# A change to a kernel

A Trainium2 kernel in raw Bass. Each change is traced through the code before it is run; then its result is given, and at the end why.

## The inputs

From the reference program:

~~~python
D_MODEL = 1024
BATCH = 1
SEQ = 256
DEPTH = 2
GRID_W = 64
CTX_LEN = 256
EPS = 1e-6
F32 = jnp.float32
MLA_HEADS = 4
MLA_Q_RANK = 256
MLA_KV_RANK = 128
MLA_NOPE = 64
MLA_ROPE = 32
MLA_V = 64
MLA_QK = MLA_NOPE + MLA_ROPE
Q_BLOCK = 128
ROPE_BASE = 10000.0
HG_HEADS = 4
HG_DK = 64
HG_DV = 64
ML_HEADS = 4
ML_DK = 64
ML_DV = 64
RT_HEADS = 4
RT_DK = 64
RT_DV = 64
CHUNK = 64
N_BRANCH = 4
BRANCH_W = 256
D_FF = 4 * D_MODEL
IN_SIZES = (
    MLA_Q_RANK, MLA_KV_RANK, MLA_ROPE,
    HG_HEADS * HG_DK, HG_HEADS * HG_DV, HG_HEADS * HG_DK, HG_HEADS * HG_DK, HG_HEADS * HG_DV,
    ML_HEADS * ML_DK, ML_HEADS * ML_DK, ML_HEADS * ML_DV, ML_HEADS * ML_DV, 4 * ML_HEADS,
    RT_HEADS * RT_DK, RT_HEADS * RT_DK, RT_HEADS * RT_DV, RT_HEADS * RT_DV,
    N_BRANCH * D_MODEL,
)
IN_WIDTH = sum(IN_SIZES)
kernel_name = 'hybrid_mla_hgrn2_mlstm_retention_dit'
~~~

The reference program's inputs, by name, type and shape:

~~~text
x: float32 [1, 256, 1024]
c: float32 [1, 1024]
ctx: float32 [1, 256, 1024]
c_ctx: float32 [1024]
w_mod: float32 [2, 1024, 6144]
b_mod: float32 [2, 6144]
norm1_g: float32 [2, 1024]
norm2_g: float32 [2, 1024]
w_in: float32 [2, 1024, 7856]
mla_qa_g: float32 [2, 256]
mla_kva_g: float32 [2, 128]
w_uq: float32 [2, 256, 384]
w_ukv: float32 [2, 128, 512]
mla_qn_g: float32 [2, 96]
mla_kn_g: float32 [2, 96]
hg_lb_raw: float32 [2, 256]
hg_norm_g: float32 [2, 64]
ml_gate_b: float32 [2, 16]
ml_norm_g: float32 [2, 64]
rt_decay_logit: float32 [2, 2, 4]
rt_norm_g: float32 [2, 64]
w_branch: float32 [2, 4, 256, 1024]
w_out: float32 [2, 1024, 1024]
w_ff1: float32 [2, 1024, 4096]
w_ff2: float32 [2, 4096, 1024]
~~~

## The kernel

This version passes the check below. Parts that the changes do not touch are left out, as marked.

~~~python
from contextlib import ExitStack
import concourse.bass as bass
from concourse import mybir
ALU = mybir.AluOpType
ACT = mybir.ActivationFunctionType
F32 = mybir.dt.float32
F32R = mybir.dt.float32r
BF16 = mybir.dt.bfloat16
U16 = mybir.dt.uint16
AX_X = mybir.AxisListType.X
P = 128
D = 1024
KD = D // P
LAT = 256
# ... lines 15 to 42 left out
    def up(self, event):
        self.count += 1
        self.events[event] = self.count
        return self.sem, 1
    def at(self, event):
        return self.sem, self.reached.get(event, 1)
def extra(l, stage, i):
    if l:
        return []
    if stage == "ff":
        return [("mod",) + DOTS[i - 1]] if 0 < i <= len(DOTS) else []
    if stage == "in":
        return [("mod", 0, 12 + IN_EXTRA.index(i))] if i in IN_EXTRA else []
# ... lines 56 to 132 left out
def build(nc, io, reached):
    with ExitStack() as ctx:
# ... lines 135 to 250 left out
        LE = [unit(36 + 3 * d, 3).rearrange("p (s t) -> p s t", s=6) for d in range(2)]
# ... lines 252 to 258 left out
        GP = sb("GP", 256)[:, :].rearrange("p (s g) -> p s g", s=4)
# ... lines 260 to 282 left out
        product = signal("product")
# ... lines 284 to 300 left out
        s_dot = signal("modulation_products")
# ... lines 302 to 315 left out
        s_la = signal("mlstm_scalar")
        s_lv = signal("mlstm_vector")
# ... lines 318 to 346 left out
        def sources(key):
            kind, l = key[0], key[1]
            if kind == "mod" and key[1:] in MIXER_DOTS + DOTS:
                n = (MIXER_DOTS + DOTS).index(key[1:])
                return [(0, 2048, io["w_mod_rows"][:, n * 2048:(n + 1) * 2048])]
            if kind == "mod":
# ... lines 353 to 386 left out
        def read(eng, name):
            eng.wait_ge(*product.at(name))
            return bank_of(name)
        def freed(name, sig, event):
            new_frees[name] = (sig, event)
# ... lines 392 to 399 left out
        def _(pe):
# ... lines 401 to 694 left out
            def hgrn_far(l):
# ... lines 696 to 698 left out
                for s in range(2):
                    for n in range(2):
                        for h, ps in enumerate(outs):
                            d = (h + n + s) % 2
                            if n:
                                pe.wait_ge(*product.at(("far", l, s, h)))
                            last = scores(ps[:, s * 256:(s + 1) * 256], d, h, LAT + s * P, P, query(d, h, 0, LAT), n == 0, n == 1)
                            if n == 0:
                                last.then_inc(*product.up(("far", l, s, h)))
# ... lines 708 to 755 left out
            def mlstm_turn(l):
                for r, src in enumerate((GP, FP)):
# ... lines 758 to 762 left out
            def mlstm_scores(l, h):
                near, far = [slice(64 * x, 64 * x + 64) for x in (h % 2, 1 - h % 2)]
                j = h // 2
                if h == 0:
                    pe.wait_ge(*s_la.at(("swapped", l)))
                pair = [bank(("lqk", l, h, b)) for b in range(2)]
                for i in range(2):
                    s = slice(i * P, (i + 1) * P)
                    for ps, k, q in ((pair[0], LK[near, j, s], LQ[near, j, 0:LAT]), (pair[1], LK2[far, j, s], LQ2[far, j, :])):
# ... lines 772 to 781 left out
            def mlstm(l):
# ... lines 783 to 789 left out
                for h in range(HEADS):
                    for d in range(2):
                        ps = bank(("lM", l, h, d))
                        one = tab("ident")[32 * d:32 * d + 4, 32 * d + h:32 * d + h + 1].broadcast_to([4, P])
                        pe.matmul(ps[:, 0:nt], one, LMAX[32 * d:32 * d + 4, 0:nt],
                                  start=True, stop=True).then_inc(*product.up(("lM", l, h, d)))
# ... lines 796 to 800 left out
            def mlstm_values(l, h):
                for d in range(2):
                    ps = bank(("lo", l, h, d))
                    pe.wait_ge(*s_lv.at(("prob", l, h, d)))
                    for g in range(2 if l == 0 else 1):
                        for i in range(2):
# ... lines 807 to 811 left out
                            for n, (b, s) in enumerate(blocks):
                                last = pe.matmul(o, LE[d][:, b, i * P:(i + 1) * P], LV[:, s, h, :],
                                                 start=(n == 0), stop=(n == len(blocks) - 1))
                    last.then_inc(*product.up(("lo", l, h, d)))
# ... lines 816 to 919 left out
            def mla_weights(l, t):
                s0 = first_key(t)
                for h in range(HEADS):
                    pe.wait_ge(*s_aa.at(("exp", l, t, h)))
# ... lines 924 to 1064 left out
        def _(sp):
            def load(n):
                key = plan[n]
                if n >= SLOTS and blocks_last:
# ... lines 1069 to 1071 left out
                    if before[0] == "mod" and before[1:] in MIXER_DOTS + DOTS:
                        user = s_dot
# ... lines 1074 to 1105 left out
            for n in range(3, len(plan)):
# ... lines 1107 to 1119 left out
                if plan[n] == ("gate", 0, MLA, 3):
                    for b in (18, 19):
                        sp.wait_ge(*s_dot.at(("mod", 0, b - 2)))
# ... lines 1123 to 1145 left out
        def _(act):
            def square(l, w, k):
# ... lines 1148 to 1150 left out
                if l > 0 or w > 0:
                    x = (l if w else l - 1, 0 if w else 1, k)
                    if k == KD - 1:
                        for s in range(n // LAT):
                            a = slice(s * LAT, (s + 1) * LAT)
                            act.wait_ge(*s_x.at(("x", *x) if (s + 1) * LAT == n else ("first", *x)))
                            act.activation(ACC[:, k, a], X[:, k, a], ACT.Square, scale=D ** -0.5)\
# ... lines 1158 to 1160 left out
                act.activation(ACC[:, k, 0:n], X[:, k, 0:n], ACT.Square, scale=D ** -0.5)\
                    .then_inc(*s_sq.up(("sq", l, w, k)))
            def norm(l, w):
# ... lines 1164 to 1178 left out
                for s in range(1 if l == 0 and w == 0 else n // LAT):
# ... lines 1180 to 1183 left out
                    act.activation(r, ps[:, 0:a.stop - a.start], ACT.Ln, bias=tab("eps")).then_inc(*s_sq.up(("ln", l, w, s)))
                    act.wait_ge(*s_sq.at(("ln", l, w, s)))
                    act.activation(r, r, ACT.Exp, scale=-0.5).then_inc(*s_sq.up(("rt", l, w, s)))
# ... lines 1187 to 1191 left out
                for k in range(KD):
                    for s in range(n // LAT):
# ... lines 1194 to 1198 left out
                        last = act.activation(high[:, k, a], raw[:, k, a], ACT.Identity, bias=shift[:, k, s:s + 1])
# ... lines 1200 to 1226 left out
            def part_high(l, part):
# ... lines 1228 to 1230 left out
                if (l, part) == (1, PARTED[1]):
                    act.wait_ge(*s_dot.at(("mod",) + DOTS[-1]))
# ... lines 1233 to 1272 left out
            def merged_high(l, ks):
                nt = T if l == 0 else LAT
                for k in ks:
                    act.wait_ge(*s_ma.at(("acc", l, MLA, k)))
                    act.activation(A_HI[:, k, 0:nt], ACC[:, k, 0:nt], ACT.Copy, scale=0.5).then_inc(*s_mh.up(("a", l, k)))
# ... lines 1278 to 1298 left out
            def evac(l, name, j):
                nt = T if l == 0 else LAT
                key = (name, l, j)
                if name in ("hff", "hfb"):
                    ps = read(act, key)
                    keys, r = (EARLY, FW) if name == "hff" else (LATE, BW)
                    for i in range(2):
                        src = ps[64 * i:64 * i + 64, :]
                        act.activation(keys[r, 2 * j + i, :], src, ACT.Sigmoid, scale=-1.0)
# ... lines 1308 to 1322 left out
                elif name == "mk":
                    ps = read(act, key)
                    last = act.activation(LK[:, j, :], ps[:, :], ACT.Copy, scale=HD ** -0.5)
# ... lines 1326 to 1351 left out
            def branch_features(n, l):
                nt = T if l == 0 else LAT
                for j in range(2):
                    ps = read(act, ("o", n, l, j))
                    act.activation(SQ[:, j, 0:nt], ps[:, 0:nt], ACT.Square, scale=HD ** -0.5)\
# ... lines 1357 to 1359 left out
                for j in range(2):
                    ps = read(act, ("os", n, l, j))
                    freed(("os", n, l, j), "branch_raw", ("oln", n, l, j))
                    act.activation(RS[:, j, 0:nt], ps[:, 0:nt], ACT.Ln, bias=tab("eps")).then_inc(*s_oa.up(("oln", n, l, j)))
                for j in range(2):
                    act.wait_ge(*s_oa.at(("oln", n, l, j)))
                    act.activation(RS[:, j, 0:nt], RS[:, j, 0:nt], ACT.Exp, scale=-0.5).then_inc(*s_oa.up(("ort", n, l, j)))
            def branch_tokens(l):
                rounds = range(2 if l == 0 else 1)
                act.wait_ge(*s_lp.at(("add", l, HEADS - 1)))
                for g in rounds:
                    src = LOT[:, 2 * g:2 * g + 2, :, :].rearrange("p s h f -> p (s h f)")
                    act.activation(SQ[:, g, :], src, ACT.Square).then_inc(*s_oa.up(("osq", ML, l, g)))
                retention_decay(l, 0)
                retention_decay(l, 1)
                act.preload_act_table(ACT.Sqrt)
                for g in rounds:
                    act.wait_ge(*s_ov.at(("sum", ML, l, g)))
                    act.activation(broot[:, g, :], bsum[:, g, :], ACT.Sqrt, bias=tab("eps"), scale=1.0 / HD)\
                        .then_inc(*s_oa.up(("ort", ML, l, g)))
            def gate(l, n, m):
                nt = T if l == 0 else LAT
                ps = read(act, ("gt", l, n, m))
                freed(("gt", l, n, m), "merge_gate", ("sg", l, n, m))
                i = MERGES.index((l, n, m))
                if i >= 3:
                    before = MERGES[i - 3]
                    act.wait_ge(*(s_mv.at(("mp", *before)) if before[1] == HG else s_ma.at(("acc", *before))))
                act.activation(SG[:, i % 3, 0:nt], ps[:, 0:nt], ACT.Tanh, scale=0.5).then_inc(*s_sg.up(("sg", l, n, m)))
            def merge(l, n, ms=range(KD), parts=True, ahead=()):
                for m in ms:
                    gate_first = n == ML and m == 0
                    if m % 2 == 0 and not gate_first and parts:
                        part_high(l, next_part(("gate", n, m // 2)))
                    if m not in ahead:
                        gate(l, n, m)
                    if gate_first:
                        part_high(l, next_part(("gate", n, m // 2)))
                    if n == MLA and m >= 2:
                        merged_high(l, [m - 2])
            def log_sigmoid_parts(a, b, src):
                act.activation(a, src, ACT.Abs).then_inc(*s_la.up(("ls", "abs", act_step[0])))
                act.wait_ge(*s_la.at(("ls", "abs", act_step[0])))
                act.activation(a, a, ACT.Exp, scale=-1.0).then_inc(*s_la.up(("ls", "exp", act_step[0])))
                act.wait_ge(*s_la.at(("ls", "exp", act_step[0])))
                last = act.activation(b, a, ACT.Ln, bias=1.0)
                act_step[0] += 1
                return last
            act_step = [0]
            def mlstm_gates(l):
                act.wait_ge(*s_pv.at(("mg", l, 0)))
                f = gates.rearrange("p s (d x h) -> p s d x h", d=2, x=2)[:, :, :, 1, :]
                act.wait_ge(*s_lv.at(("fcopy", l)))
                log_sigmoid_parts(gtmp, gtmp2, logf).then_inc(*s_la.up(("ln1p", l)))
            def swap_halves(l):
                act.wait_ge(*s_pa.at(("mk", l, 1)))
                for o, i in ((LQ2, LQ[:, :, 0:LAT]), (LK2, LK[:, :, LAT:T])):
                    for x in range(2):
                        a, b = slice(64 * x, 64 * x + 64), slice(64 - 64 * x, P - 64 * x)
                        last = act.activation(o[a], i[b], ACT.Copy)
                last.then_inc(*s_la.up(("swapped", l)))
            def mlstm(l):
                nt = T if l == 0 else LAT
                nb = 6 if l == 0 else 4
                ps = read(act, ("lm", l))
                freed(("lm", l), "mlstm_scalar", ("em", l))
                act.activation(EMT[:, 0:nt // P, :], ps[:, 0:nt // 2].rearrange("p (s g) -> p s g", g=64), ACT.Exp,
                               scale=-1.0).then_inc(*s_la.up(("em", l)))
# ... lines 1428 to 1435 stand in the diff
                    act.wait_ge(*s_rv.at(("deccopy", l)))
                    log_sigmoid_parts(sm[:, 16 + 8 * l:24 + 8 * l], sm[:, 32 + 8 * l:40 + 8 * l], sm[:, 8 * l:8 * l + 8])\
                        .then_inc(*s_la.up(("rln", l)))
            def retention_decay(l, h):
                if h == 0:
                    act.wait_ge(s_rtab.sem, 16 * (l + 1))
                    act.wait_ge(*s_rv.at(("lgam", l)))
                for d, (far, e) in enumerate(((RADF, RD[h]), (RADB, RDB))):
                    if h and d:
                        act.wait_ge(*s_rp.at(("d", l, h - 1)))
                    act.activation(e, far, ACT.Exp, scale=lgam(l, d, h)).then_inc(*s_ra.up(("e", l, h, d)))
            def mla_keys(l):
                act.wait_ge(*s_og.at(("og", HG, l, 1)))
                ps = read(act, ("kv", l, 0))
                act.activation(AKV, ps[:, :], ACT.Copy).then_inc(*s_aa.up(("kvc", l)))
                freed(("kv", l, 0), "mla_scalar", ("kvsq", l))
                act.activation(SQ[:, 0, :], ps[:, :], ACT.Square).then_inc(*s_aa.up(("kvsq", l)))
            def mla_latents(l):
                nt = T if l == 0 else LAT
                last_round = 1 if l == 0 else 0
                for j in range(2):
                    ps = read(act, ("ql", l, j))
                    act.activation(AQL[:, j, 0:nt], ps[:, 0:nt], ACT.Copy).then_inc(*s_aa.up(("qlc", l, j)))
                    if j:
                        act.wait_ge(*product.at(("ot", ML, l, 0)))
                    freed(("ql", l, j), "mla_scalar", ("qlsq", l, j))
                    act.activation(QL_SQ[j][:, 0:nt], ps[:, 0:nt], ACT.Square).then_inc(*s_aa.up(("qlsq", l, j)))
                act.wait_ge(*s_og.at(("og", ML, l, last_round)))
                merge(l, ML, [0])
                act.preload_act_table(ACT.Sqrt)
                ps = read(act, ("kvs", l))
                freed(("kvs", l), "mla_scalar", ("kvrt", l))
                act.activation(aroot[:, 0:4], ps[:, 0:4], ACT.Sqrt, bias=tab("eps"), scale=1.0 / 128)\
                    .then_inc(*s_aa.up(("kvrt", l)))
                ps = read(act, ("qls", l))
                freed(("qls", l), "mla_scalar", ("qlrt", l))
                act.activation(aroot[:, 4:4 + nt // P], ps[:, 0:nt // P], ACT.Sqrt, bias=tab("eps"), scale=1.0 / 256)\
                    .then_inc(*s_aa.up(("qlrt", l)))
                retention_decay(l, 2)
            def mla_head_norms(l):
                nt = T if l == 0 else LAT
                merge(l, ML, [1])
                for x, bs in enumerate((range(3), (2, 0, 1))):
                    n = nt if x == 0 else T
                    for b in bs:
                        if (x, b) == (1, 2):
                            act.wait_ge(*s_aa.at(("krope", l)))
                            src = KROPE
                        else:
                            act.wait_ge(*s_av.at((("aqc", "akc")[x], l, b)))
                            src = (AQ, AK)[x][:, b, 0:n]
                        act.activation(ASQ[x][b][:, 0:n], src, ACT.Square, scale=QK ** -0.5)\
                            .then_inc(*s_aa.up(("hsq", l, x, b)))
                retention_decay(l, 3)
                merge(l, ML, [2])
                act.preload_act_table_set("natural_log_exp_and_others")
                for x in range(2):
                    n = nt if x == 0 else T
                    ps = read(act, ("ahs", l, x))
                    freed(("ahs", l, x), "mla_scalar", ("hln", l, x))
                    r = ASQ[x][1][:, 0:n]
                    act.activation(r, ps[:, 0:n], ACT.Ln, bias=tab("eps")).then_inc(*s_aa.up(("hln", l, x)))
                    act.wait_ge(*s_aa.at(("hln", l, x)))
                    act.activation(r, r, ACT.Exp, scale=-0.5).then_inc(*s_aa.up(("hrt", l, x)))
                merge(l, ML, [3, 4])
            def mla_exp(l, t):
                g, i = divmod(t, 2)
                w = T - P * first_key(t)
                for h in range(HEADS):
                    act.wait_ge(*s_av.at(("nmax", l, t, h // 2)))
                    ps = bank_of(("as", l, t, h))
                    freed(("as", l, t, h), "mla_scalar", ("exp", l, t, h))
# ... lines 1508 to 1510 left out
                    act.activation(AP_[h][:, 0:w], ps[:, 0:w], ACT.Exp, bias=sm[:, c:c + 1], scale=QK ** -0.5,
                                   accum_out=asum[:, g, 4 * i + h:4 * i + h + 1]).then_inc(*s_aa.up(("exp", l, t, h)))
# ... lines 1513 to 1624 left out
        def _(dve):
            def norm(l, w):
# ... lines 1627 to 1645 left out
                for k in range(KD):
# ... lines 1647 to 1652 left out
                    for s in range(n // LAT):
# ... lines 1654 to 1658 left out
                        last = dve.scalar_tensor_tensor(out=raw[:, k, a], in0=X[:, k, a], scalar=coefv[:, l, w, k, s:s + 1],
                                                        in1=RS[:, 0, a], op0=ALU.mult, op1=ALU.mult)
# ... lines 1661 to 1683 left out
            def part_low(l, part, halves=range(2)):
                i = place[part_key(l, part)]
                raw = ring[:, (i % SLOTS) * SLOT:(i % SLOTS + 1) * SLOT]
                hi, lo = high_of(part), low_of(l, part)
                a, b = IN_COLS[part[1]] if part[0] == "in" else (0, 256)
                h = KD * (b - a) // 2
                for x in halves:
                    c = slice(h * x, h * (x + 1))
                    dve.wait_ge(*s_mh.at(("w", l, part, x)))
                    dve.tensor_tensor(lo[:, c], raw[:, c], hi[:, c], ALU.subtract).then_inc(*s_ml.up(("w", l, part, x)))
# ... lines 1694 to 1711 left out
            def merged_low(l, ks):
                nt = T if l == 0 else LAT
                for k in ks:
                    dve.wait_ge(*s_mh.at(("a", l, k)))
                    dve.scalar_tensor_tensor(out=A_LO[:, k, 0:nt], in0=ACC[:, k, 0:nt], scalar=0.5, in1=A_HI[:, k, 0:nt],
                                             op0=ALU.mult, op1=ALU.subtract)\
                        .then_inc(*s_ml.up(("a", l, k)))
            def split_low(l, f):
                i = place[ff_block(l, f)]
                raw = ring[:, (i % SLOTS) * SLOT:(i % SLOTS + 1) * SLOT]
                hi, lo = ff_parts(l, f)
                for x in range(2):
                    a = slice(1024 * x, 1024 * (x + 1))
                    dve.wait_ge(*s_whi.at((l, f, x)))
                    dve.tensor_tensor(lo[:, a], raw[:, a], hi[:, a], ALU.subtract).then_inc(*s_wlo.up((l, f, x)))
# ... lines 1727 to 1733 left out
            def first_modulation(i):
# ... lines 1735 to 1742 left out
                dve.scalar_tensor_tensor(out=coefv[:, 0, 0, k], in0=modv[:, 0, 8 + 2 * i:10 + 2 * i, :], scalar=1.0,
                                         in1=prm(0, "g1")[:, k].unsqueeze(2).broadcast_to([P, 2, 2]),
                                         op0=ALU.add, op1=ALU.mult).then_inc(*s_mod.up(("coef", 0, 0, i)))
                dve.wait_ge(*s_mod.at(("coef", 0, 0, i)))
            def mixer_dot(b):
# ... lines 1748 to 1758 left out
                else:
                    w = weights(dve, ("mod", 0, b))[:, 0:2048]
                w = w.rearrange("p (j k) -> p j k", j=2)
                for j in range(2):
                    if b > MIXER_DOTS[0][1] or j:
                        dve.wait_ge(*s_dot.at(("scratch", 0, b, 0) if j else ("scratch", 0, b - 1, 1)))
                    dve.scalar_tensor_tensor(out=scratch, in0=w[:, j, :], scalar=1.0, in1=rows[:, 0, :],
                                             op0=ALU.mult, op1=ALU.mult, accum_out=modv[:, 0, 2 * b + j, 0:1])\
                        .then_inc(*s_dot.up(("scratch", 0, b, j)))
                    last = dve.scalar_tensor_tensor(out=w[:, j, :], in0=w[:, j, :], scalar=1.0, in1=rows[:, 1, :],
                                                    op0=ALU.mult, op1=ALU.mult, accum_out=modv[:, 0, 2 * b + j, 1:2])
                last.then_inc(*s_dot.up(("mod", 0, b)))
                new_last["mod", 0, b] = ("mod", 0, b)
                if (0, b) in SUMS:
                    dot_sums(*SUMS[0, b])
            def dot(key):
# ... lines 1775 to 1779 left out
                for j in range(2):
                    for s in range(sides):
                        if s + 1 < sides and (l, b, j) != DOTS[0] + (0,):
                            dve.wait_ge(*s_dot.at(("scratch", l, b, 0) if j else
                                                  ("scratch",) + DOTS[DOTS.index((l, b)) - 1] + (1,)))
                        last = dve.scalar_tensor_tensor(out=w[:, j, :] if s + 1 == sides else dotted,
                                                        in0=w[:, j, :], scalar=1.0, in1=crow[:, s, :],
                                                        op0=ALU.mult, op1=ALU.mult,
                                                        accum_out=modv[:, l, 2 * b + j, s:s + 1])
                        if s + 1 < sides:
                            last.then_inc(*s_dot.up(("scratch", l, b, j)))
                last.then_inc(*s_dot.up(key))
# ... lines 1792 to 1794 left out
            def dot_sums(l, b, n):
                sides = dot_sides(l, b)
                dve.wait_ge(*s_dot.at(("mod", l, b + n - 1)))
# ... lines 1798 to 1802 left out
                for w, scale in ((0, 4), (1, 16)):
                    if (l or w) and b <= scale < b + n:
                        dve.scalar_tensor_tensor(out=coefv[:, l, w, :, 0:sides],
                                                 in0=modv[:, l, 24 * w + 8:24 * w + 16, 0:sides], scalar=1.0,
                                                 in1=prm(l, ("g1", "g2")[w]).unsqueeze(2).broadcast_to([P, KD, sides]),
                                                 op0=ALU.add, op1=ALU.mult).then_inc(*s_mod.up(("coef", l, w)))
# ... lines 1809 to 1833 left out
            def hgrn_gates(l, name, keys, r):
                oml, lb = lbt[:, 8 + 4 * l:12 + 4 * l], lbt[:, 4:8]
                for j in range(2):
                    dve.wait_ge(*s_pa.at((name, l, j)))
                    for h in (2 * j, 2 * j + 1):
                        dve.tensor_scalar(keys[r, h, :], keys[r, h, :], oml[r, h:h + 1], None, ALU.mult)
                        last = dve.tensor_scalar(FT[r, h, :], FT[r, h, :], oml[r, h:h + 1], lb[r, h:h + 1], ALU.mult, ALU.add)
                last.then_inc(*s_hd.up((("kf", "kf0")[name == "hff"], l)))
            def hgrn_place(l, L):
                if L == 0:
                    if l == 0:
                        dve.wait_ge(s_masks.sem, 16)
                    for c in range(4 if l == 0 else 2):
                        ps = read(dve, ("hl", l, 0, c))
                        freed(("hl", l, 0, c), "hgrn_probs", ("self", l, c))
                        dve.tensor_tensor(PT[l][:, :, c, :], ps[:, :].rearrange("p (h t) -> p h t", h=HEADS),
                                          tab("ident").unsqueeze(1).broadcast_to([P, 4, P]), ALU.mult)\
# ... lines 1851 to 1871 left out
            def hgrn_decay0(l):
# ... lines 1873 to 1877 left out
                for queries, r, side in ((LATE, FW, "late"), (EARLY, BW, "early")):
                    q = queries[r, :, 0:nt]
                    dve.tensor_tensor(q, q, FT[r, :, 0:nt], ALU.mult).then_inc(*s_hd.up((side, l, 1)))
            def scale(tile, rows, t0, t1, L):
# ... lines 1882 to 1888 left out
                return dve.tensor_tensor(v, v, f, ALU.mult)
            def gate_product(l, L):
# ... lines 1891 to 1894 left out
                dve.tensor_tensor(F_AT[2 * L], f[:, :, :, 0], f[:, :, :, 1], ALU.mult).then_inc(*s_hd.up(("gate", l, 2 * L)))
            def decay(l, L):
# ... lines 1897 to 1900 left out
                for tile, side in ((LATE, "late"), (EARLY, "early")):
                    dve.wait_ge(*s_hd.at((side, l, L)))
                    rows = slice(0, P) if l == 0 or L < 128 else FW if tile is LATE else BW
                    scale(tile, rows, 0, T if l == 0 else LAT, L).then_inc(*s_hd.up((side, l, 2 * L) if l == 0 or L < 128 else
                                                                                   ("lat" + side, l, 2 * L)))
            def context_decay(l, L):
                for tile, side, rows in ((LATE, "late", BW), (EARLY, "early", FW)):
                    if L > 1:
                        dve.wait_ge(*s_hd.at(("ctx" + side, l, L)))
                    scale(tile, rows, LAT, T, L).then_inc(*s_hd.up(("ctx" + side if L < 128 else side, l, 2 * L)))
            def branch_features(n, l):
# ... lines 1912 to 1914 left out
                for j in range(2):
                    dve.wait_ge(*s_oa.at(("ort", n, l, j)))
                    freed(("o", n, l, j), "branch_normed", ("on", n, l, j))
                    dve.scalar_tensor_tensor(out=RS[:, j, 0:nt], in0=bank_of(("o", n, l, j))[:, 0:nt], scalar=gain,
                                             in1=RS[:, j, 0:nt], op0=ALU.mult, op1=ALU.mult)\
# ... lines 1920 to 1922 left out
                for j in range(2):
                    dve.wait_ge(*s_ov.at(("on", n, l, j)))
                    dve.wait_ge(*s_pa.at((name, l, 1)))
                    dve.tensor_tensor(OUT[:, n % 2, j, 0:nt], RS[:, j, 0:nt], gate[:, j, 0:nt], ALU.mult)\
# ... lines 1927 to 1929 left out
            def branch_tokens(l):
# ... lines 1931 to 1935 left out
                for g in rounds:
# ... lines 1937 to 1941 left out
                    dve.tensor_tensor(RS[:, g, :].rearrange("p (x f) -> p x f", f=HD),
                                      src.rearrange("p (x f) -> p x f", f=HD),
                                      r.unsqueeze(2).broadcast_to([P, 8, HD]), ALU.mult)\
                        .then_inc(*s_ov.up(("on", ML, l, g)))
                part_low(l, ("gate", ML, 0))
                for g in rounds:
# ... lines 1948 to 1951 left out
                    for j in range(2):
                        last = dve.scalar_tensor_tensor(out=OUT[:, ML % 2, j, a], in0=ps[:, j * 256:(j + 1) * 256],
                                                        scalar=prm(l, "mln"), in1=LO[:, j, a], op0=ALU.mult, op1=ALU.mult)
                    last.then_inc(*s_og.up(("og", ML, l, g)))
            def merge(l, n, ms=range(KD), parts=True):
                nt = T if l == 0 else LAT
                for m in ms:
                    if m % 2 == 0 and parts:
                        part_low(l, next_part(("gate", n, m // 2)))
                    dve.wait_ge(*s_sg.at(("sg", l, n, m)))
                    ps = read(dve, ("br", l, n, m))
                    freed(("br", l, n, m), "merge_product", ("mp", l, n, m))
                    g = SG[:, MERGES.index((l, n, m)) % 3, 0:nt]
                    dve.scalar_tensor_tensor(out=ACC[:, m, 0:nt] if n == HG else g, in0=g, scalar=1.0, in1=ps[:, 0:nt],
                                             op0=ALU.add, op1=ALU.mult)\
                        .then_inc(*s_mv.up(("mp", l, n, m)))
                    if n == MLA and m >= 2:
                        merged_low(l, [m - 2])
            def mlstm_gates(l):
                g = gates.rearrange("p s (d x h) -> p s d x h", d=2, x=2)
                dve.wait_ge(*s_pv.at(("mg", l, 0)))
                if l:
                    dve.wait_ge(*product.at(("lT", l - 1, 1)))
                dve.tensor_copy(logf, g[:, :, :, 1, :]).then_inc(*s_lv.up(("fcopy", l)))
                dve.wait_ge(*s_la.at(("ln1p", l)))
                dve.wait_ge(*s_lv.at(("fcopy", l)))
                dve.scalar_tensor_tensor(out=logf.rearrange("p s d h -> p (s d h)"),
                                         in0=logf.rearrange("p s d h -> p (s d h)"), scalar=0.0,
                                         in1=gtmp2.rearrange("p s d h -> p (s d h)"), op0=ALU.min, op1=ALU.subtract)\
                    .then_inc(*s_lv.up(("logf", l)))
                for d, seq in ((0, (2, 3, 0, 1)), (1, (3, 2, 1, 0))):
                    dve.wait_ge(*s_lv.at(("logf", l)))
                    last = dve.tensor_copy(lbefore[:, seq[1], d, :], logf[:, seq[0], d, :])
                    for i in (1, 2):
                        last.then_inc(*s_lv.up(("before", l, d, i)))
                        dve.wait_ge(*s_lv.at(("before", l, d, i)))
                        last = dve.tensor_tensor(lbefore[:, seq[i + 1], d, :], lbefore[:, seq[i], d, :],
                                                 logf[:, seq[i], d, :], ALU.add)
                    last.then_inc(*s_lv.up(("before", l, d, 3)))
            def mlstm_columns(l):
                g = gates.rearrange("p s (d x h) -> p s d x h", d=2, x=2)
                ps = read(dve, ("lF", l))
                freed(("lF", l), "mlstm_vector", ("cols", l, 0))
                f = ps[:, 0:32].rearrange("p (s d h) -> p s d h", s=4, d=2)
                fp = FP.rearrange("p s (d x) -> p s d x", d=2)[:, :, :, 0:HEADS]
                gp = GP.rearrange("p s (d x) -> p s d x", d=2)[:, :, :, 0:HEADS]
                dve.tensor_copy(fp, f).then_inc(*s_lv.up(("cols", l, 1)))
                dve.tensor_tensor(gp, g[:, :, :, 0, :], f, ALU.subtract).then_inc(*s_lv.up(("cols", l, 0)))
            def mlstm_rows(l):
                rows = slice(0, 64)
                ps = read(dve, ("lT", l, 0))
                freed(("lT", l, 0), "mlstm_vector", ("grow", l))
                dve.tensor_copy(LROWS, ps[rows, :]).then_inc(*s_lv.up(("grow", l)))
                dve.wait_ge(*s_lv.at(("grow", l)))
                dve.memset(LMAX, 0.0).then_inc(*s_lv.up(("mz", l)))
                dve.wait_ge(*s_lv.at(("mz", l)))
                b, f0 = LROWS[32:36, ::-1], LROWS[0:4, :]
                dve.tensor_tensor_scan(LMAX[32:36, ::-1], b, b, 0.0, ALU.max, ALU.max)
                dve.tensor_tensor_scan(LMAX[0:4, LAT:T], f0[:, LAT:T], f0[:, LAT:T], 0.0, ALU.max, ALU.max)\
                    .then_inc(*s_lv.up(("mc", l)))
                dve.wait_ge(*s_lv.at(("mc", l)))
                dve.tensor_tensor_scan(LMAX[0:4, 0:LAT], f0[:, 0:LAT], f0[:, 0:LAT], LMAX[0:4, T - 1:T],
                                       ALU.max, ALU.max).then_inc(*s_lv.up(("ml", l)))
                dve.wait_ge(*s_lv.at(("ml", l)))
                ps = read(dve, ("lT", l, 1))
                freed(("lT", l, 1), "mlstm_vector", ("rows", l))
                dve.tensor_tensor(LSUM, ps[rows, :], LMAX, ALU.add).then_inc(*s_lv.up(("rows", l)))
            def mlstm(l):
                nt = T if l == 0 else LAT
                nb = 6 if l == 0 else 4
# ... lines 2022 to 2031 stand in the diff
                        last.then_inc(*s_lv.up(("dist", l, h, d)))
                    if h:
                        mlstm_out(l, h - 1)
                    for d in range(2):
                        dve.wait_ge(*s_lp.at(("mask", l, h, d)))
# ... lines 2037 to 2043 stand in the diff
                mlstm_out(l, HEADS - 1)
            def mlstm_out(l, h):
                n = 4 if l == 0 else 2
                for d in range(2):
                    ps = read(dve, ("lo", l, h, d))
                    freed(("lo", l, h, d), "mlstm_vector", ("out", l, h, d))
                    o = ps[:, 0:n * 65].rearrange("p (s f) -> p s f", f=65)
                    den, em = o[:, :, HD], EMT[:, 0:n, 32 * d + h]
                    t = lden[:, 4 * d:4 * d + n]
                    dve.wait_ge(*s_la.at(("em", l)))
                    dve.tensor_tensor(t, den, em, ALU.max).then_inc(*s_lv.up(("max", l, h, d)))
                    dve.wait_ge(*s_lv.at(("max", l, h, d)))
                    dve.scalar_tensor_tensor(out=t, in0=den, scalar=-1.0, in1=t, op0=ALU.mult, op1=ALU.max)\
                        .then_inc(*s_lv.up(("den", l, h, d)))
                    dve.wait_ge(*s_lv.at(("den", l, h, d)))
                    dve.reciprocal(t, t).then_inc(*s_lv.up(("rcp", l, h, d)))
                    dve.wait_ge(*s_lv.at(("rcp", l, h, d)))
                    if d == 0:
                        out = LOT[:, 0:n, h, :]
                    else:
                        if h >= 2:
                            dve.wait_ge(*s_lp.at(("add", l, h - 2)))
                        out = LTMP[:, h % 2, 0:n * HD].rearrange("p (s f) -> p s f", f=HD)
                    dve.tensor_tensor(out, o[:, :, 0:HD], t.unsqueeze(2).broadcast_to([P, n, HD]), ALU.mult)\
                        .then_inc(*s_lv.up(("out", l, h, d)))
            def lower_bounds():
                dve.tensor_tensor(lbt[:, 0:4], prm(1, "lb"), prm(0, "lb"), ALU.subtract).then_inc(*s_mod.up("lbdiff"))
                for l in range(DEPTH):
                    dve.tensor_copy(sm[:, 8 * l:8 * l + 8], prm(l, "dec")).then_inc(*s_rv.up(("deccopy", l)))
            def retention_decays():
                for l in range(DEPTH):
                    dve.wait_ge(*s_la.at(("rln", l)))
                    dve.scalar_tensor_tensor(out=sm[:, 8 * l:8 * l + 8], in0=sm[:, 8 * l:8 * l + 8], scalar=0.0,
                                             in1=sm[:, 32 + 8 * l:40 + 8 * l], op0=ALU.min, op1=ALU.subtract)\
                        .then_inc(*s_rv.up(("lgam", l)))
            def retention_turn(l):
                for x, src in enumerate((RQ, RK)):
                    ps = read(dve, ("rr", l, x))
                    freed(("rr", l, x), "retention_vector", ("sin", l, x))
                    dve.wait_ge(s_rtab.sem, 16 * (l + 1))
                    tmp = unit(20).rearrange("p (j t) -> p j t", j=2)
                    v = src[:, :, 0:LAT]
                    dve.tensor_tensor(tmp, ps[:, :].rearrange("p (j t) -> p j t", j=2),
                                      RSIN.unsqueeze(1).broadcast_to([P, 2, LAT]), ALU.mult).then_inc(*s_rv.up(("sin", l, x)))
                    dve.tensor_tensor(v, v, RCOS.unsqueeze(1).broadcast_to([P, 2, LAT]), ALU.mult)\
                        .then_inc(*s_rv.up(("cos", l, x)))
                    dve.wait_ge(*s_rv.at(("cos", l, x)))
                    dve.tensor_tensor(v, v, tmp, ALU.add).then_inc(*s_rv.up(("rot", l, x)))
                    dve.wait_ge(*s_rv.at(("rot", l, x)))
            def retention_probs(l, j):
                for b in range(3 if l == 0 else 2):
                    for h in (2 * j, 2 * j + 1):
                        if b == 0:
                            dve.wait_ge(*s_rp.at(("d", l, h)))
                        ps = read(dve, ("rqk", l, h, b))
                        freed(("rqk", l, h, b), "retention_vector", ("prob", l, h, b))
                        dve.scalar_tensor_tensor(out=RPTS[h][b], in0=ps[:, :], scalar=HD ** -0.5,
                                                 in1=RD[h][:, 512 * (b % 2):512 * (b % 2) + 512],
                                                 op0=ALU.mult, op1=ALU.mult).then_inc(*s_rv.up(("prob", l, h, b)))
            def retention(l):
                merge(l, ML, [5])
# ... lines 2105 to 2109 left out
            def mla_latents(l):
# ... lines 2111 to 2118 left out
                for j in range(2):
                    last = dve.scalar_tensor_tensor(out=AQL[:, j, 0:nt], in0=AQL[:, j, 0:nt], scalar=prm(l, "qa")[:, j:j + 1],
                                                    in1=ps[:, 0:nt], op0=ALU.mult, op1=ALU.mult)
# ... lines 2122 to 2124 left out
                dve.scalar_tensor_tensor(out=AKV, in0=AKV, scalar=prm(l, "kva"), in1=ps[:, :],
                                         op0=ALU.mult, op1=ALU.mult).then_inc(*s_av.up(("kvn", l)))
# ... lines 2127 to 2139 left out
            def mla_head_norms(l):
# ... lines 2141 to 2152 left out
                for x in range(2):
                    n = nt if x == 0 else T
                    dve.wait_ge(*s_aa.at(("hrt", l, x)))
                    for b in (2, 0, 1):
                        src = KROPE if (x, b) == (1, 2) else (AQ, AK)[x][:, b, 0:n]
                        dve.scalar_tensor_tensor(out=(AQ, AK)[x][:, b, 0:n], in0=src,
                                                 scalar=prm(l, ("qn", "kn")[x])[:, b:b + 1], in1=ASQ[x][1][:, 0:n],
                                                 op0=ALU.mult, op1=ALU.mult).then_inc(*s_av.up(("hn", l, x, b)))
                merge(l, ML, [3, 4])
            def mla_turn(l):
# ... lines 2163 to 2166 left out
                dve.tensor_tensor(tmp, ps[:, :].rearrange("p (x t) -> p x t", x=2),
                                  ASIN.unsqueeze(1).broadcast_to([P, 2, LAT]), ALU.mult).then_inc(*s_av.up(("sin", l)))
                dve.tensor_tensor(AROPE, AROPE, ACOS.unsqueeze(1).broadcast_to([P, 2, LAT]), ALU.mult)\
# ... lines 2170 to 2172 left out
            def mla_max(l, t, pair):
# ... lines 2174 to 2180 left out
                dve.tensor_scalar(sm[:, c + 8:c + 10], sm[:, c:c + 2], -(QK ** -0.5), None, ALU.mult)\
                    .then_inc(*s_av.up(("nmax", l, t, pair)))
            def residual(l, product_key, event):
# ... lines 2184 to 2188 left out
                for s in range(nt // LAT):
# ... lines 2190 to 2192 left out
                    last = dve.scalar_tensor_tensor(out=X[:, m, a], in0=ps[:, a],
                                                    scalar=modv[:, l, 16 + 24 * w + m, s:s + 1], in1=x[:, m, a],
                                                    op0=ALU.mult, op1=ALU.add)
# ... lines 2196 to 2198 left out
            dve.memset(GP, 0.0)
# ... lines 2200 to 2204 left out
            for l in range(DEPTH):
# ... lines 2206 to 2213 left out
                if l == 0:
                    dve.wait_ge(*s_sil.at("lb"))
                    dve.tensor_scalar(lbt[:, 8:12], zero4, -1.0, 1.0, ALU.mult, ALU.add)
                    dve.tensor_scalar(lbt[:, 12:16], lbt[:, 4:8], -1.0, 1.0, ALU.mult, ALU.add).then_inc(*s_mod.up("oml"))
# ... lines 2218 to 2229 left out
                if l == 0:
                    dve.wait_ge(*s_dot.at(("mod", 0, 11)))
# ... lines 2232 to 2285 left out
                for t, (before, after) in enumerate(RT_FILL[l]):
# ... lines 2287 to 2289 left out
                    if t == last_tile:
                        dve.wait_ge(*s_aa.at(("exp", l, t, HEADS - 1)))
# ... lines 2292 to 2297 left out
                for j in range(2):
# ... lines 2299 to 2301 left out
                    dve.tensor_tensor(OUT[:, MLA % 2, j, 0:nt], PS[ROTATING + j][:, 0:nt], RS[:, j, 0:nt], ALU.mult)\
                        .then_inc(*s_og.up(("og", MLA, l, j)))
                out_low(MLA, l)
                for m in range(KD):
                    merge(l, MLA, [m], parts=l > 0 or m > 0)
                    if l == 0 and m in (3, 4, 5):
                        mixer_dot({3: 16, 4: 17, 5: 18}[m])
                merged_low(l, [KD - 2, KD - 1])
                for m in range(KD):
                    if m in (0, 2, 4):
                        part_low(l, ("out", 1 + m // 2))
                    if m == 0:
                        dve.wait_ge(s_xr.sem, 16 * (l + 1))
                    if m == KD - 1:
                        sum_square(l, 1, m - 1)
                    residual(l, ("wo", l, m), ("x", l, 0, m))
                    if 1 < m < KD - 1:
                        sum_square(l, 1, m - 1)
                    if l == 0 and m == 0:
                        mixer_dot(19)
                    if m == 4:
                        split_low(l, 0)
                    if m == KD - 1:
                        split_low(l, 1)
                norm(l, 1)
                split_low(l, 2)
                for f in range(FF_STEPS):
                    kind, _, b, *half = ff_block(l, f)
                    if kind == "ff1":
                        hidden(l, 2 * b)
                    for key in extra(l, "ff", f - 1) if f else []:
                        dot(key)
                    if 0 < f and f + 2 < FF_STEPS:
                        split_low(l, f + 2)
                    if kind == "ff1":
                        hidden(l, 2 * b + 1)
                    else:
                        if f == FF_STEPS - 1 and l + 1 < DEPTH:
                            part_low(l + 1, ("in", "hff"))
                            part_low(l + 1, ("in", "hfb"))
                        if half[0]:
                            dve.wait_ge(*s_x.at(("half", l, 1, b)))
                        if half[0] and b == KD - 1 and l + 1 < DEPTH:
                            sum_square(l + 1, 0, b - 1)
                        residual(l, ("f2", l, b, half[0]), (("half", "x")[half[0]], l, 1, b))
                        if half[0] and 1 < b < KD - 1 and l + 1 < DEPTH:
                            sum_square(l + 1, 0, b - 1)
        @block.gpsimd
        def _(pool):
            def merge(l, n, ms=range(KD)):
                nt = T if l == 0 else LAT
                for m in ms:
                    pool.wait_ge(*s_mv.at(("mp", l, n, m)))
                    before = MERGES[MERGES.index((l, n, m)) - KD]
                    if before[1] != HG:
                        pool.wait_ge(*s_ma.at(("acc", *before)))
                    pool.tensor_tensor(ACC[:, m, 0:nt], ACC[:, m, 0:nt], SG[:, MERGES.index((l, n, m)) % 3, 0:nt], ALU.add)\
                        .then_inc(*s_ma.up(("acc", l, n, m)))
            def hidden(l, m):
                nt = T if l == 0 else LAT
                r = RS[:, m % 2, 0:nt]
                pool.wait_ge(*s_f1.at(("relu", l, m)))
                if m >= 3:
                    pool.wait_ge(*s_f2.at(("hid", l, m - 3)))
                pool.tensor_tensor(SG[:, m % 3, 0:nt], r, r, ALU.mult).then_inc(*s_fp.up(("sq", l, m)))
# ... lines 2367 to 2377 stand in the diff
                        add(l, h - 1)
                add(l, HEADS - 1)
            def add(l, h):
                n = 4 if l == 0 else 2
                pool.wait_ge(*s_lv.at(("out", l, h, 1)))
                o = LOT[:, 0:n, h, :]
                pool.tensor_tensor(o, o, LTMP[:, h % 2, 0:n * HD].rearrange("p (s f) -> p s f", f=HD), ALU.add)\
                    .then_inc(*s_lp.up(("add", l, h)))
            def retention_decay(l, h):
                for d, e in enumerate((RD[h], RDB)):
                    pool.wait_ge(*s_ra.at(("e", l, h, d)))
                    pool.tensor_tensor(e[:, 0:512], e[:, 0:512], tabb(("mf", "mb")[d]), ALU.mult)\
                        .then_inc(*s_rp.up(("dm", l, h, d)))
                pool.wait_ge(*s_rp.at(("dm", l, h, 1)))
                pool.tensor_tensor(RD[h], RD[h], RDB, ALU.add).then_inc(*s_rp.up(("d", l, h)))
            pool.wait_ge(s_masks.sem, 16)
            for l in range(DEPTH):
                mlstm(l)
                retention_decay(l, 0)
                retention_decay(l, 1)
                merge(l, ML, [0])
                retention_decay(l, 2)
                merge(l, ML, [1])
                retention_decay(l, 3)
                merge(l, ML, range(2, KD))
                merge(l, RT)
                merge(l, MLA)
                for m in range(32):
                    hidden(l, m)
        new = {name: s.events for name, s in signals.items()}
        new["block_last"], new["frees"], new["banks"] = new_last, new_frees, new_banks
        return new
def tables():
    import numpy as np
    f = np.float32
    p = np.arange(P)
    t = np.arange(LAT)
    tf = np.zeros((P, NTF), f)
    def put(name, value):
        tf[:value.shape[0], TF[name][0]:TF[name][1]] = value
    put("ident", np.eye(P, dtype=f))
    put("ones", np.ones((P, P), f))
    put("upto", (p[:, None] <= p[None]).astype(f))
    put("from", (p[:, None] >= p[None]).astype(f))
    put("eps", np.full((P, 1), EPS, f))
    put("sel16", (p[:, None] % 16 == np.arange(16)[None]).astype(f))
    put("sel", (p[:, None] % 32 == np.arange(32)[None]).astype(f))
    def turn(m, start, half):
        for i in range(half):
            m[start + half + i, start + i] = -1
            m[start + i, start + half + i] = 1
    rotm, rotr = np.zeros((P, P), f), np.zeros((P, P), f)
    for start in range(0, P, 16):
        turn(rotm, start, 8)
    for start in (0, 64):
        turn(rotr, start, 32)
    put("rotm", rotm)
    put("rotr", rotr)
    inv = (10000.0 ** (-np.arange(0, 16, 2, dtype=f) / 16)).astype(f)
    ang = [((t // 64).astype(f)[None] * inv[:, None]), ((t % 64).astype(f)[None] * inv[:, None])]
    tm = np.zeros((P, 2 * LAT), f)
    for h in range(HEADS):
# ... lines 2440 to 2446 left out
    far = np.abs(t[None, None] - s).astype(f).reshape(P, 512)
    fwd = (LAT + t[None, None] - s).astype(f).reshape(P, 512)
    bwd = (LAT - t[None, None] + s).astype(f).reshape(P, 512)
    tr = np.concatenate([far, fwd, far, bwd, np.cos(a).astype(f), np.sin(a).astype(f)], 1)
# ... lines 2451 to 2536 left out
~~~

## The check

Each version is built for the chip and then run in the instruction-level simulator with its race detector on. The run must end, and the outputs must be finite and agree with the reference within bounds. A version can fail by a data race, a semaphore race, a deadlock, NaN or inf, wrong values, a read of memory that it has not written, or a refusal by the build. The simulator fills memory that was never written with NaN and refuses most reads of bytes that still belong to an earlier tile.

## Change 1, to the kernel above

~~~diff
--- before.py
+++ after.py
@@ -1428,8 +1428,15 @@
                 for h in range(HEADS):
                     for d in range(2):
                         act.wait_ge(*s_lv.at(("dist", l, h, d)))
-                        act.activation(LE[d][:, 0:nb, :], LE[d][:, 0:nb, :], ACT.Exp, scale=-1.0)\
-                            .then_inc(*s_la.up(("exp", l, h, d)))
+                        for b in ((0, 4) if l == 0 else (0,)):
+                            e = LE[d][:, b:b + 2, :]
+                            act.activation(e, e, ACT.Exp, scale=-1.0).then_inc(*s_la.up(("exp", l, h, d, b)))
+                        ps = read(act, ("lM", l, h, d))
+                        freed(("lM", l, h, d), "mlstm_scalar", ("far", l, h, d))
+                        for s in (2, 3):
+                            last = act.activation(LE[d][:, s, :], ps[:, 0:LAT], ACT.Exp,
+                                                  bias=GP[:, s, 32 * d + h:32 * d + h + 1], scale=-1.0)
+                        last.then_inc(*s_la.up(("far", l, h, d)))
                     merge(l, HG, HG_FILL[h])
             def retention_decays():
                 for l in range(DEPTH):
@@ -2022,10 +2029,9 @@
                 for h in range(HEADS):
                     for d in range(2):
                         ps = read(dve, ("lM", l, h, d))
-                        freed(("lM", l, h, d), "mlstm_vector", ("dist", l, h, d))
                         if h:
                             dve.wait_ge(*product.at(("lo", l, h - 1, d)))
-                        for b in range(nb):
+                        for b in ((0, 1, 4, 5) if l == 0 else (0, 1)):
                             s, q0 = (b, 0) if b < 4 else (b - 2, LAT)
                             last = dve.tensor_scalar(LE[d][:, b, :], ps[:, q0:q0 + LAT],
                                                      GP[:, s, 32 * d + h:32 * d + h + 1], 0.0, ALU.subtract, ALU.max)
@@ -2037,7 +2043,12 @@
                         for b in range(nb // 2):
                             ps = read(dve, ("lqk", l, h, b))
                             e = LE[d][:, 2 * b:2 * b + 2, :]
-                            last = dve.tensor_tensor(e, ps[:, :].rearrange("p (s t) -> p s t", s=2), e, ALU.mult)
+                            qk = ps[:, :].rearrange("p (s t) -> p s t", s=2)
+                            if b == 1:
+                                dve.wait_ge(*s_la.at(("far", l, h, d)))
+                                last = dve.scalar_tensor_tensor(out=e, in0=e, scalar=1.0, in1=qk, op0=ALU.min, op1=ALU.mult)
+                            else:
+                                last = dve.tensor_tensor(e, qk, e, ALU.mult)
                             freed(("lqk", l, h, b), "mlstm_vector", ("prob", l, h, 1))
                         last.then_inc(*s_lv.up(("prob", l, h, d)))
                     merge(l, HG, HG_FILL[h])
@@ -2367,11 +2378,11 @@
             def mlstm(l):
                 for h in range(HEADS):
                     for d in range(2):
-                        pool.wait_ge(*s_la.at(("exp", l, h, d)))
                         m = tabb(("mf", "mb")[d]).rearrange("p (s t) -> p s t", s=2)
                         parts = (0, 4) if l == 0 else (0,)
                         for b in parts:
                             e = LE[d][:, b:b + 2, :]
+                            pool.wait_ge(*s_la.at(("exp", l, h, d, b)))
                             last = pool.tensor_tensor(e, e, m, ALU.mult)
                         last.then_inc(*s_lp.up(("mask", l, h, d)))
                     if h:
~~~

### Trace

1. The hunks, in order.
- ScalarE `mlstm`: the single Exp over `LE[d][:, 0:nb]` becomes Exps over slots 0:2 and (l = 0) 4:6, with events `("exp", l, h, d, b)` on `s_la`. A new read of PSUM bank `("lM", l, h, d)` and of `GP` writes slots 2 and 3; new event `("far", l, h, d)`; the bank's release moves to that event.
- VectorE `mlstm`, first part: `freed(("lM", ...))` is removed; the `dist` loop writes only slots 0, 1, 4, 5 (l = 0) or 0, 1 (l = 1).
- VectorE `mlstm`, second part: for `b == 1` a wait on `far` and a `scalar_tensor_tensor` (min 1.0, times `qk`) on slots 2:4.
- GpSimd `mlstm`: the wait on `exp` moves inside the `parts` loop, keyed by b.

2. Values of slots 2 and 3. Old: `tensor_scalar(LE[d][:, b, :], ps[:, q0:q0 + LAT], GP[...], 0.0, ALU.subtract, ALU.max)` with s = b, q0 = 0, then Exp with scale −1, giving exp(−max(ps − g, 0)). New: `activation(LE[d][:, s, :], ps[:, 0:LAT], ACT.Exp, bias=GP[:, s, 32 * d + h...], scale=-1.0)`. The Trainium skill, "ScalarE: Activation LUTs", gives the result as the function of scale times input plus bias, here exp(g − ps). Then min(exp(g − ps), 1) = exp(−max(ps − g, 0)), since exp is monotone. The column range 0:256 and `s` = 2, 3 match the old b = 2, 3. The arithmetic is equal.

3. Can exp(g − ps) overflow before the min? `ps` is `LMAX[32 * d + h, 0:nt]` broadcast over partitions by the `one` matmul. For d = 0 the latent scan starts from `LMAX[0:4, T - 1:T]`, the maximum of the context rows and 0. For d = 1 `LMAX[32:36, ::-1]` scans from T − 1 downward, so columns 256..511 come first. `GP` slots 2 and 3 are tokens 256..511, which `mlstm_turn` transposes into those rows (body left out, lines 758 to 762). On the printed scans every latent column of `LMAX` is at least every context g, so the exponent is near or below 0 and the result stays finite.

4. Does ScalarE read bank `lM` while VectorE still reads it? VectorE's reads end with `last.then_inc(*s_lv.up(("dist", l, h, d)))`, on the last of 4 (l = 0) or 2 (l = 1) instructions. ScalarE opens each (h, d) trip with `act.wait_ge(*s_lv.at(("dist", l, h, d)))`, before the new `read`. The Trainium skill, "PSUM — Partial Sum Buffer", says two engines in one bank and quadrant collide even when both read, and that the VectorE queue is strict FIFO. The passing code already leans on the last-instruction increment for all its slots and for the bank's release. The `dist` wait separates the two readers; `read(act, ...)` also waits on `product` for the matmul.

5. Is the bank released too early? Release is now `("mlstm_scalar", ("far", l, h, d))`, incremented on the s = 3 activation, the last reader. It follows `dist` through step 4, so both readers are covered. The signal name matches `s_la = signal("mlstm_scalar")`, and exactly one `freed` remains for the key.

6. Write-after-read on `LE[d]` slots 2, 3 by ScalarE. The previous reader is PE, `pe.matmul(o, LE[d][:, b, i * P:(i + 1) * P], ...)`, ending in `("lo", l, h - 1, d)`. VectorE keeps `dve.wait_ge(*product.at(("lo", l, h - 1, d)))` before its `dist` writes, so lo(h−1, d) → dist(h, d) → ScalarE's wait → new write. For h = 1, 2, 3 the chain holds; lo(h−1, d) itself followed `prob`, VectorE's last write there. For h = 0 the old first writer was VectorE at this point, after whatever frees `unit(36 + 3 * d, 3)`; the new writer comes after `dist`, hence later than that point on VectorE.

7. Is `GP` written before ScalarE reads it? `dve.memset(GP, 0.0)` and `mlstm_columns` with event `("cols", l, 0)` write it. VectorE's `dist` instructions read `GP` too, later in its stream, and `lM` depends on the transposed `GP` through PE. ScalarE waits on `dist`, a higher count of `s_lv` than `cols`, so the write is behind it. The rewrite for l = 1 comes after VectorE's `dve.wait_ge(*s_la.at(("far", l, h, d)))` for h = 3, d = 1 of layer 0, which closes the other direction. A `[128,1]` fp32 SBUF pointer bias with a PSUM source is the same form as `bias=sm[:, c:c + 1]` in `mla_exp`, and legal for ScalarE.

8. GpSimd. l = 0: waits `("exp", 0, h, d, 0)`, masks slots 0:2, waits `("exp", 0, h, d, 4)`, masks 4:6. l = 1: only b = 0. ScalarE's tuple `(0, 4) if l == 0 else (0,)` equals `parts`, so each waited key is raised; a missing key would fall to `reached.get(event, 1)`, and none is missing. The two GpSimd writes touch disjoint slots, and neither touches 2:4, which ScalarE writes concurrently.

9. VectorE `prob`. After `dve.wait_ge(*s_lp.at(("mask", l, h, d)))`: b = 0 slots 0:2, b = 1 slots 2:4 behind `far`, b = 2 slots 4:6 (l = 0; `nb // 2` = 3, for l = 1 it is 2). Slots read in l = 1: 0, 1 written by `dist`, 2, 3 by ScalarE; none unwritten. The new instruction has one SBUF input, one PSUM input and an immediate, the form of `merge`'s `scalar_tensor_tensor` with `in1=ps`. Neighbouring instructions write disjoint slots.

10. Does the later release close a cycle? Old release: dist(h, d) on VectorE. New: far(h, d) on ScalarE. ScalarE order: em, then per h: wait dist(h,0), exp, far(h,0), wait dist(h,1), exp, far(h,1), `merge(l, HG, HG_FILL[h])`. far(h, d) needs, beyond what the old exp(h, d) needed, only `product` of lM(h, d), already implied by dist(h, d). So far sits at the old exp's place in the stream. The new edge is PE's reuse of that bank waiting on ScalarE reaching trip (h, d), which requires `merge(HG_FILL[h−1])`, thus PE's `gt` matmuls. A cycle needs PE to reuse bank lM(h, d) before issuing those `gt` products. VectorE runs its own `merge(l, HG, HG_FILL[h - 1])`, which waits on `("sg", l, n, m)` from ScalarE's `gate`, before dist(h, d). The old release therefore already lay behind ScalarE's gates for h − 1. What ScalarE's `merge` adds is `part_high`, issued before the gate of each even m, so also behind an `sg` wait unless VectorE and ScalarE lists differ; both use `HG_FILL[h]`. For h = 0, far needs `em` from bank `("lm", l)`; the PE order of `lm` against bank reuse is partly in lines 783 to 789 and 796 to 800, left out. With d = 1: far(h,1) needs far(h,0) and dist(h,1) only. The printed lines show no cycle.

11. Semaphore `s_la`: one incrementing engine, counts regenerated by `up`; per trip 3 increments (l = 0) or 2 (l = 1) in place of 1, each wait naming a single count.

12. Weighing. Values are equal, every slot has a writer, no cycle appears. The riskiest new access is ScalarE's read of bank `lM` together with its write to `LE[d]` slots 2, 3; `act.wait_ge(*s_lv.at(("dist", l, h, d)))` closes both, through VectorE's wait on `lo`. The remaining doubt is the unprinted PE bank order at h = 0. The forecast is a pass.

Verdict before the run: it passes the check (chance of passing: 85 in 100).

### Result

The version passed the check. It also gave the right result on a Trainium2 chip.

## Why change 1 passed

A near version failed with a data race:

~~~text
PsumBankConflict: PSUM bank conflict (core 0): DVE READ(ps5) and the earlier Activation READ(ps5) both use PSUM bank 5, partitions 0-31, and nothing orders them: the earlier instruction is Activation instruction #145 and engine DVE is only synchronized with Activation instructions through #142.
Prior Instruction I-10773 : ACT Activation out=[dt.float32@arena_set+19200:[[23040, 128], [1, 256]]] in=[dt.float32@ps5_set:[[512, 128], [1, 256]], dt.float32@GP_set+192:[[256, 128], [1, 1]], -1, 0] func=ActivationFunctionType.Exp  update:S[mlstm_scalar]++1
[cut]
~~~

From that version to this one:

~~~diff
--- before.py
+++ after.py
@@ -1428,18 +1428,14 @@
                 for h in range(HEADS):
                     for d in range(2):
+                        act.wait_ge(*s_lv.at(("dist", l, h, d)))
+                        for b in ((0, 4) if l == 0 else (0,)):
+                            e = LE[d][:, b:b + 2, :]
+                            act.activation(e, e, ACT.Exp, scale=-1.0).then_inc(*s_la.up(("exp", l, h, d, b)))
                         ps = read(act, ("lM", l, h, d))
-                        if l + h + d == 0:
-                            act.wait_ge(*s_dot.at(("mod", 0, 15)))
-                        if h:
-                            act.wait_ge(*product.at(("lo", l, h - 1, d)))
+                        freed(("lM", l, h, d), "mlstm_scalar", ("far", l, h, d))
                         for s in (2, 3):
                             last = act.activation(LE[d][:, s, :], ps[:, 0:LAT], ACT.Exp,
                                                   bias=GP[:, s, 32 * d + h:32 * d + h + 1], scale=-1.0)
                         last.then_inc(*s_la.up(("far", l, h, d)))
-                        freed(("lM", l, h, d), "mlstm_scalar", ("exp", l, h, d, 0))
-                        act.wait_ge(*s_lv.at(("dist", l, h, d)))
-                        for b in ((0, 4) if l == 0 else (0,)):
-                            e = LE[d][:, b:b + 2, :]
-                            act.activation(e, e, ACT.Exp, scale=-1.0).then_inc(*s_la.up(("exp", l, h, d, b)))
                     merge(l, HG, HG_FILL[h])
             def retention_decays():
~~~

The most exposed place is PSUM bank `("lM", l, h, d)`. After the change it has two readers, VectorE's `dist` loop and ScalarE's new Exp into `LE[d][:, s, :]`. The Trainium skill, "PSUM — Partial Sum Buffer", states the deciding rule: two engines in one bank and quadrant at once collide, reads against reads included. The message applies the same rule.

The line that keeps it right is `act.wait_ge(*s_lv.at(("dist", l, h, d)))` at the head of each trip, ahead of `read(act, ("lM", l, h, d))`. `dist` is raised on VectorE's last read of the bank.

The near version placed that wait after the `for s in (2, 3)` activations, so neither engine's read of the bank waited for the other's: for the bank they shared only the matmul's `product` event, and ScalarE's other waits there (`s_dot` on the first trip, `lo` for h > 0) do not cover VectorE's `dist` reads. I-10773 reads `ps5` with bias `GP_set+192`. With 64 columns per slot, 192 = 3 × 64 + 0, which is s = 3, d = 0, h = 0. The VectorE instruction is cut from the message; it is likely a `dist` `tensor_scalar`.

The early wait also replaces the near version's ScalarE wait on `("lo", l, h - 1, d)`, because VectorE waits on that event before raising `dist`. The release on `far` follows both readers. The chip run gave the right result as well.

The trace in hindsight. Step 4 decided it: it asked whether ScalarE reads bank `lM` while VectorE does, cited the read-against-read rule, and closed on the `dist` wait, the line whose later position broke the near version.

Among the steps that rested on left-out lines were step 3 (the body of `mlstm_turn`), step 6 for h = 0 (what frees `unit(36 + 3 * d, 3)`), and step 10 (PE's bank order around `("lm", l)`). The run settles them for these inputs: it ended, the outputs were finite, and no race was reported. Step 9 supported the new `scalar_tensor_tensor` by its likeness to `merge`; the build accepted it.

To carry over. When a change gives a PSUM bank a second reading engine, check that a wait that covers the first reader's last read stands before the second engine's first read, since a shared wait on the matmul does not order the two readers. Check also that the bank's release event follows both.
